# A change to a kernel

A Trainium2 kernel in raw Bass. Each change is traced through the code before it is run; then its result is given, and at the end why.

## The inputs

From the reference program:

~~~python
D_MODEL = 1024
BATCH = 1
SEQ = 512
DEPTH = 2
RET_HEADS = 4
RET_QK_DIM = 128
RET_V_DIM = 256
RET_QK_W = RET_HEADS * RET_QK_DIM
RET_V_W = RET_HEADS * RET_V_DIM
RET_CHUNK = 128
ROPE_BASE = 10000.0
POOL_WINDOWS = (2, 4, 8, 16)
POOL_GROUPS = 4
POOL_GROUP_DIM = D_MODEL // 8
POOL_W = POOL_GROUPS * POOL_GROUP_DIM
N_BRANCH = 2
IN_W = 2 * RET_QK_W + 2 * RET_V_W + POOL_W + N_BRANCH * D_MODEL
IN_SPLITS = (RET_QK_W, 2 * RET_QK_W, 2 * RET_QK_W + RET_V_W, 2 * RET_QK_W + 2 * RET_V_W,
             2 * RET_QK_W + 2 * RET_V_W + POOL_W, 2 * RET_QK_W + 2 * RET_V_W + POOL_W + D_MODEL)
N_EXPERTS = 16
N_GROUPS = 4
EXPERTS_PER_GROUP = N_EXPERTS // N_GROUPS
TOP_K = 2
D_EXPERT = D_MODEL // 2
MOE_BLOCK = 256
EPS = 1e-6
kernel_name = "hybrid_retention_pool_grouped_moe_adaln"
_drawn_inputs = setup_inputs
def setup_inputs(seed: int = 0) -> dict:
    key = jax.random.key(seed)
    ks = jax.random.split(key, 20)
    f32 = jnp.float32
    nrm = lambda k, shape, sc: jax.random.normal(k, shape, f32) * sc
    return {
        "x": nrm(ks[0], (BATCH, SEQ, D_MODEL), 1.0),
        "c": nrm(ks[1], (BATCH, D_MODEL), 1.0),
        "w_ada": nrm(ks[2], (DEPTH, D_MODEL, 6 * D_MODEL), 0.5 * D_MODEL ** -0.5),
        "b_ada": nrm(ks[3], (DEPTH, 6 * D_MODEL), 0.02),
        "norm1_g": 1.0 + nrm(ks[4], (DEPTH, D_MODEL), 0.02),
        "norm2_g": 1.0 + nrm(ks[5], (DEPTH, D_MODEL), 0.02),
        "w_in": nrm(ks[6], (DEPTH, D_MODEL, IN_W), D_MODEL ** -0.5),
        "w_ret_o": nrm(ks[7], (DEPTH, RET_V_W, D_MODEL), RET_V_W ** -0.5),
        "pool_w": nrm(ks[8], (DEPTH, POOL_GROUPS, POOL_GROUP_DIM, POOL_GROUP_DIM), POOL_GROUP_DIM ** -0.5),
        "pool_scale": 1.0 + nrm(ks[9], (DEPTH, POOL_W), 0.1),
        "w_pool_o": nrm(ks[10], (DEPTH, POOL_W, D_MODEL), POOL_W ** -0.5),
        "w_out": nrm(ks[11], (DEPTH, D_MODEL, D_MODEL), D_MODEL ** -0.5),
        "w_router": nrm(ks[12], (D_MODEL, N_EXPERTS), D_MODEL ** -0.5),
        "b_router": nrm(ks[13], (N_EXPERTS,), 0.01),
        "w_e_gate": nrm(ks[14], (DEPTH, N_EXPERTS, D_MODEL, D_EXPERT), D_MODEL ** -0.5),
        "w_e_up": nrm(ks[15], (DEPTH, N_EXPERTS, D_MODEL, D_EXPERT), D_MODEL ** -0.5),
        "w_e_down": nrm(ks[16], (DEPTH, N_EXPERTS, D_EXPERT, D_MODEL), D_EXPERT ** -0.5),
        "final_g": 1.0 + nrm(ks[17], (D_MODEL,), 0.02),
    }
def setup_inputs(seed=0):
    import zlib
    import numpy as np
    out = dict(_drawn_inputs(seed))
    spreads = {}
    factors = {}
    for name, (base, spread) in spreads.items():
        noise = np.random.default_rng([zlib.crc32(name.encode()), seed]).standard_normal(out[name].shape)
        drawn = base * np.exp(spread * noise) if base else spread * noise
        out[name] = __import__('jax').numpy.asarray(drawn.astype(out[name].dtype))
    for name, factor in factors.items():
        out[name] = (out[name] * factor).astype(out[name].dtype)
    return out
~~~

## The kernel

This version passes the check below. Parts that the changes do not touch are left out, as marked.

~~~python
from contextlib import ExitStack
import numpy as np
import concourse.bass as bass
from concourse import mybir
F32 = mybir.dt.float32
F32R = mybir.dt.float32r
I32 = mybir.dt.int32
ALU = mybir.AluOpType
ACT = mybir.ActivationFunctionType
AX = mybir.AxisListType.X
P = 128
D = 1024
T = 512
DEPTH = 2
NT = T // P
HEADS = 4
DK = 128
DV = 256
WINDOWS = (2, 4, 8, 16)
NE = 16
NG = 4
EPS = 1e-6
CAP = 128
# ... lines 24 to 38 left out
RAW_SLOTS = 8
W_SLOTS = 4
# ... lines 41 to 61 left out
STREAM = layer_stream()
RAW_OF_W = {s[1]: r for r, s in enumerate(STREAM) if s[0] == "w"}
# ... lines 64 to 91 left out
def constants():
# ... lines 93 to 101 left out
    put("iota", np.tile(i, (P, 1)))
    diag, diag0, off = np.zeros((P, 4, P)), np.zeros((P, 4, 16)), np.zeros((P, 4, 16))
    for g, w in enumerate(WINDOWS):
        a = np.zeros((2 * P, 2 * P))
        for s in range(2 * P):
            lo = max(s + 1 - w, 0)
# ... lines 108 to 128 left out
    both = np.stack([np.concatenate([cos, cos], 1), np.concatenate([-sin, sin], 1)])
    return np.ascontiguousarray(both.reshape(2, NT, P, DK).transpose(2, 0, 1, 3).astype(np.float32))
def build(nc, w, x_in, c_in, consts, rotary, ada_rows, pool_w, pool_scale, final_g, out):
# ... lines 132 to 134 left out
    y_rows = nc.dram_tensor("y_rows", (2 * T, D), F32, kind="Internal").ap()
    h_tiles = h_rows.rearrange("(j t p) d -> t p j d", j=2, t=NT)
    y_tiles = y_rows.rearrange("(j t p) d -> t p j d", j=2, t=NT)
    with ExitStack() as ctx:
        def sem(name):
            return ctx.enter_context(nc.semaphore(name))
        at = (nc.sbuf_base + 63) // 64 * 64
        def region(kib):
            nonlocal at
            at += int(kib * 1024)
            return at - int(kib * 1024)
        def sb(name, shape, dtype, offset):
            return nc.alloc_sbuf_tensor_at(name, shape, dtype, offset=offset)
        raw = sb("raw", [P, RAW_SLOTS, 1024], F32, region(32))
        w_hi = sb("w_hi", [P, W_SLOTS, 1024], F32R, region(16))
# ... lines 150 to 155 stand in the diff
        q_rot = sb("q_rot", [P, NT, 512], F32, A)
        k_rot = sb("k_rot", [P, NT, 512], F32, A + 8192)
        qT = sb("qT", [P, HEADS, T], F32, A + 16384)
        kT = sb("kT", [P, HEADS, T], F32, A + 24576)
        yT_hi = sb("yT_hi", [P, 8, T], F32R, A)
        yT_lo = sb("yT_lo", [P, 8, T], F32R, A + 16384)
        xgT_hi = sb("xgT_hi", [P, 2, D], F32R, A + 8192)
        xgT_lo = sb("xgT_lo", [P, 2, D], F32R, A + 16384)
# ... lines 164 to 170 stand in the diff
        first_part = sb("first_part", [P, 4, 512], F32, A + 20480)
        o_hot = sb("o_hot", [P, 8, P], F32, A)
        o_x = sb("o_x", [P, D], F32, A + 4096)
        o_xT = sb("o_xT", [P, 8, P], F32, A + 8192)
        o_w = sb("o_w", [P, 1024], F32, A + 12288)
        o_sig = sb("o_sig", [P, 2, 256], F32, A + 16384)
# ... lines 177 to 179 left out
        B = region(16)
# ... lines 181 to 183 left out
        y_out = sb("y_out", [P, 2, D], F32, B)
# ... lines 185 to 213 left out
        def small(name, n, dtype=F32):
            return sb(name, [P, n], dtype, region(((n * 4 + 63) // 64) * 64 / 1024))
        router_at = B + 8192
        def router_small(name, n, dtype=F32):
            nonlocal router_at
            router_at += (n * 4 + 63) // 64 * 64
            return sb(name, [P, n], dtype, router_at - (n * 4 + 63) // 64 * 64)
# ... lines 221 to 237 left out
        probs = router_small("probs", 64)
        s4 = router_small("s4", 16)
        s4b = router_small("s4b", 16)
        rt = router_small("rt", 128)
        pairs = router_small("pairs", 96)
        lg_parts = router_small("lg_parts", T)
# ... lines 244 to 249 stand in the diff
        pos = router_small("pos", 80)
        ovn = router_small("ovn", 16)
        ovc = router_small("ovc", 32)
        ovd = router_small("ovd", 32)
        slotf = small("slotf", 8)
        posk = router_small("posk", 8)
# ... lines 256 to 259 left out
        ov_base = small("ov_base", 1)
# ... lines 261 to 267 left out
        def k(name):
            o, n = CONST_AT[name]
            return const[:, o:o + n]
        ps = ctx.enter_context(nc.psum_tensor("ps", [P, 8, 512], F32))
        ident = k("ident")
# ... lines 273 to 281 left out
        unit_free = sem("unit_free")
# ... lines 283 to 312 left out
        x_final = sem("x_final")
# ... lines 314 to 324 left out
        row_stored = [sem(f"row_stored{i}") for i in range(2)]
# ... lines 326 to 348 left out
        hidT_hi_ready = sem("hidT_hi_ready")
        hidT_lo_ready = sem("hidT_lo_ready")
# ... lines 351 to 356 stand in the diff
        ov_y = sem("ov_y")
        norm_done = sem("norm_done")
# ... lines 359 to 365 left out
        def w_done(l, q):
            return l * PROD + (q + 1 + W_SLOTS)
        def acc_value(l, g, t):
            return l * (4 * NGROUP) + (4 * g + t + 1 + 4)
# ... lines 370 to 375 stand in the diff
        def _(sp):
            def load(piece, s, used):
                sp.wait_ge(raw_used, used)
                if piece in UNUSED:
                    sp.sem_inc(landed[s], 16)
                    return
                sp.dma_start(raw[:, s], w[bass.ds(piece, 1)].rearrange("o p n -> (o p) n")).then_inc(landed[s], 16)
            def first_load(piece):
                if piece >= RAW_SLOTS:
                    sp.wait_ge(first_used, piece - RAW_SLOTS + 1)
                sp.dma_start(raw[:, piece % RAW_SLOTS], w[bass.ds(piece, 1)].rearrange("o p n -> (o p) n")
# ... lines 387 to 392 stand in the diff
            for piece in (PRE, PRE + 1, *range(PRE - ADA_PIECES, PRE), PRE + 2, PRE + 3):
# ... lines 394 to 397 left out
                first_load(piece)
# ... lines 399 to 406 stand in the diff
                        sp.wait_ge(w_used, w_done(l, MIX - 1))
                    else:
                        sp.wait_ge(logits_ready, l + 1)
                    first = PRE + RAW_MIX + RAW_SLOTS + 4 * i
                    sp.dma_start(ahead[:, 4 * i:4 * i + 4], w[bass.ds(l * RAW + first, 4)].rearrange("o p n -> p o n")
                                 ).then_inc(ahead_landed[i], 16)
                for s in range(RAW_SLOTS):
                    first = PRE + RAW_MIX + RAW_SLOTS + AHEAD + s
# ... lines 415 to 420 stand in the diff
            sp.wait_ge(out_stored, 16 * NT)
        def overflow_blocks(eng, l):
            apart(eng)
            start = eng.value_load(ov_range[0:1, 0:1], min_val=0, max_val=DEPTH * NOV)
# ... lines 425 to 430 left out
        def _(act):
# ... lines 432 to 436 left out
            act.dma_start(first_bias[0:1], ada_rows[0:4, 0:512].unsqueeze(0)).then_inc(first_rows_landed, 16)
# ... lines 438 to 443 left out
            def hi(l, q, r):
                act.wait_ge(landed[r % RAW_SLOTS], land_value(l, r))
                act.wait_ge(w_used, l * PROD + (q + 1))
                act.activation(w_hi[:, q % W_SLOTS], raw[:, r % RAW_SLOTS], ACT.Copy).then_inc(w_hi_ready, 1)
            def row_deviations(t):
                act.activation(squares[:], x[:, t], ACT.Square, accum_out=x_ss[:, t:t + 1])
                act.drain()
                act.activation(x_std[:, t:t + 1], x_ss[:, t:t + 1], ACT.Sqrt, bias=k("eps"),
                               scale=1.0 / D).then_inc(x_std_ready, 1)
# ... lines 453 to 460 left out
            def full_deviation(t):
                act.activation(x_std[:, t:t + 1], x_ss[:, t:t + 1], ACT.Sqrt, bias=x_ms0[:, t:t + 1],
                               scale=1.0 / D).then_inc(x_std_ready, 1)
            def x_copy(l, t, halves=(0, 1)):
                for j in halves:
                    n = 2 * t + j
                    act.wait_ge(unit_ready, unit_value(l, "h2", n))
                    act.activation(hT[:, 4 * j:4 * j + 4, t * P:(t + 1) * P],
                                   ps[:, 4 + (UNIT0["h2"] + n) % 2].rearrange("p (a b) -> p a b", a=4),
                                   ACT.Copy).then_inc(unit_free, 1)
            def last_parts_copy(l):
                act.wait_ge(parts_ready, l * 2 + 2)
                act.activation(lg_parts[:, 3 * P:T], ps[:, 1, 0:P], ACT.Copy).then_inc(parts_copied, 1)
            def unit_hi_half(l, name, n, dst, scale=1.0):
                act.wait_ge(unit_ready, unit_value(l, name, n))
                bank = 4 + (UNIT0[name] + n) % 2
                act.activation(dst, ps[:, bank].rearrange("p (a b) -> p a b", a=4) if len(dst.shape) == 3 else ps[:, bank],
                               ACT.Copy, scale=scale).then_inc(unit_hi, 1)
# ... lines 479 to 481 left out
            def retention_head(l, h):
                for n in range(3):
                    i = 3 * h + n
                    act.wait_ge(kv_used, l * 12 + (i + 1 + 2))
                    act.activation(state[:, n], kv_sum[:, n], ACT.Copy, scale=GAMMA_C[h]).then_inc(state_ready, 1)
# ... lines 487 to 502 left out
            def read_group(l, g):
                name = NAMES[g]
                for t in range(NT):
                    if name == "k":
                        copy_rows(l, "k", t)
                    elif name in ("v0", "v1"):
                        half = int(name[1])
                        acc_wait(l, g, t)
                        for j in range(2):
                            h = 2 * half + j
                            last = act.activation(y[:, t, h * DV:(h + 1) * DV], ps[:, t, j * DV:(j + 1) * DV],
                                                  ACT.Copy, scale=k("vscale")[:, h:h + 1])
                        last.then_inc(acc_free, 1)
                    elif name == "u":
# ... lines 517 to 520 left out
                        act.activation(u[:, t], ps[:, t], ACT.Copy).then_inc(acc_free, 1)
# ... lines 522 to 528 left out
                    elif name in ("ar0", "ar1"):
                        acc_wait(l, g, t)
                        if name == "ar1":
                            act.wait_ge(merged_add, l * 8 + (t + 1))
# ... lines 533 to 538 stand in the diff
                    head_deviations(l, 1)
                elif name == "R1":
                    for b in range(4, 8):
                        merged_high(l, b)
            def copy_rows(l, name, t):
# ... lines 544 to 546 left out
                act.activation(dst, ps[:, t], ACT.Copy).then_inc(acc_free, 1)
            def merged_high(l, b):
                act.wait_ge(merged_add, l * 8 + (b + 1))
                act.activation(hT_hi[:, b], merged[:, b // 4, b % 4], ACT.Copy).then_inc(merged_hi, 1)
            def during(l, name, j):
                if name == "q":
                    copy_rows(l, "q", j)
                elif name in ("v0", "v1"):
                    which, dst = ("q", qT) if name == "v0" else ("k", kT)
                    act.wait_ge(unit_ready, unit_value(l, which, j))
                    act.activation(dst[:, :, j * P:(j + 1) * P],
                                   ps[:, 4 + (UNIT0[which] + j) % 2].rearrange("p (a b) -> p a b", a=HEADS),
                                   ACT.Copy).then_inc(unit_free, 1)
# ... lines 560 to 569 left out
            def expert(l, e):
                E = l * NE + e
                q0 = l * PROD + e * EXP
                odd = e % 2
                last = e == NE - 1
                def hi_e(n):
# ... lines 576 to 582 left out
                    act.activation(w_hi[:, n % W_SLOTS], expert_piece(e, n), ACT.Copy).then_inc(w_hi_ready, 1)
                def sig(half):
                    act.wait_ge(w_used, q0 + (MIX + 4 * half + 4 + W_SLOTS))
                    act.activation(tmp[:, half, 0:256], ps[:, half, 0:256], ACT.Silu).then_inc(act_sig, 1)
                def hidT(half):
                    act.wait_ge(hidT_ready, E * 2 + (half + 1))
                    act.activation(hidT_hi[:, 256 * half:256 * half + 256], ps[:, 6 + half, 0:256],
                                   ACT.Copy).then_inc(hidT_hi_ready, 1)
# ... lines 591 to 608 left out
            def gathered_hi(E, slot):
                for j in range(2):
                    act.wait_ge(xgT_ready, E * 2 + (j + 1 + 2))
                    act.activation(xgT_hi[:, slot, 512 * j:512 * j + 512], ps[:, 4 + j], ACT.Copy).then_inc(xgT_hi_ready, 1)
            def first_row_copy(a):
                act.wait_ge(first_sum, a + 1)
                dst = (shift_row, scale_row)[a // 2]
                act.activation(dst[:, 512 * (a % 2):512 * (a % 2) + 512], ps[:, 4 + a], ACT.Copy).then_inc(first_copied, 1)
# ... lines 617 to 636 left out
            for l in range(DEPTH):
                if l:
                    for t in range(NT):
                        act.wait_ge(x_final, l * NT + (t + 1))
# ... lines 641 to 670 left out
                for e in range(NE):
                    if e == NE - 1:
                        act.wait_ge(ov_count_ready, l + 1)
                        before, count = overflow_blocks(act, l)
                    expert(l, e)
                with act.If(count > 0):
                    apart(act)
                    with act.Fori(0, count) as slot:
                        b = slot + before
# ... lines 680 to 682 left out
                        one.then_inc(ov_step, 1)
                        act.wait_ge(ov_y, b * 16 + 16)
# ... lines 685 to 698 stand in the diff
        @block.vector
        def _(v):
            v.sem_inc(raw_used, PRE + RAW_SLOTS)
            v.sem_inc(y_copied, 1)
# ... lines 703 to 716 left out
            v.tensor_copy(cond_wide[:], cond[:].unsqueeze(2).broadcast_to([P, 8, 32])).then_inc(cond_ready, 1)
            def lo(l, q, r):
                v.wait_ge(w_hi_ready, l * PROD + (q + 1))
                v.tensor_tensor(w_lo[:, q % W_SLOTS], raw[:, r % RAW_SLOTS], w_hi[:, q % W_SLOTS],
                                ALU.subtract).then_inc(raw_used, 1)
            def ada_products(j, slot, acc):
                for i in range(2):
# ... lines 724 to 731 left out
                    last = v.drain()
# ... lines 733 to 754 left out
            def inverse_deviation(before, t):
                v.wait_ge(x_std_ready, before + (t + 1))
                v.reciprocal(x_rs[:, t:t + 1], x_std[:, t:t + 1])
                v.drain()
            def first_tile_half(half):
# ... lines 760 to 764 left out
                v.tensor_tensor(h_nat[:, 0, cols], h_nat[:, 0, cols], shift_row[:, cols],
                                ALU.add).then_inc(h_ready if half else h1_half, 1)
            def norm_tile(l, which, name, t):
                if t == 0 and (l or which):
                    v.wait_ge(norm_rows, l * 64 + 32 * which)
                if t >= 2 and which == 0:
                    v.wait_ge(unit_ready, unit_value(l, name, 2 * (t - 2) + 1))
                h = h2[t] if which else h_nat[:, t % 2]
                inverse_deviation(l * 8 + 4 * which, t)
                v.scalar_tensor_tensor(h[:, 0:D], x[:, t], x_rs[:, t:t + 1], scale_row[:], ALU.mult, ALU.mult)
                v.drain()
                v.tensor_tensor(h[:, 0:D], h[:, 0:D], shift_row[:], ALU.add).then_inc(h_ready, 1)
            def norm_lo(l, name, t):
                for j in range(2):
                    unit_lo_half(l, name, 2 * t + j, hT_hi, hT_lo, t, j)
# ... lines 780 to 790 left out
            def read_group(l, g):
                name = NAMES[g]
                for t in range(NT):
                    if name in ("g0", "g1"):
                        pair = int(name[1])
# ... lines 796 to 827 left out
            def retention_pair(l, h0):
# ... lines 829 to 846 left out
                def y_tiles(h, part, bank):
# ... lines 848 to 925 left out
            def ada_pieces(l, q):
                for a, j in ada_pieces_at(q):
# ... lines 928 to 933 left out
                    last = ada_products(j, r % RAW_SLOTS, a % 2)
                    if j == ADA_PIECES - 1:
                        last.then_inc(ada_mac, 1)
            def tt(dst, a, b, op):
                one = v.tensor_tensor(dst, a, b, op)
                v.drain()
                return one
# ... lines 941 to 946 left out
            def route_tokens(l):
# ... lines 948 to 970 left out
                v.tensor_tensor(lg3, lg3, wide(r1[:]), ALU.subtract).then_inc(max_off, 1)
# ... lines 972 to 990 left out
                v.tensor_tensor(chosen[:], hots[:, 0:64], hots[:, 64:128], ALU.add).then_inc(chosen_ready, 1)
# ... lines 992 to 1004 left out
                    one = v.tensor_scalar(hot0[:, t], k("iota"), pos[:, NE * t:NE * t + 1], chosen_f[:, NE * t:NE * t + 1],
                                          ALU.is_equal, ALU.mult)
                one.then_inc(hot0_ready, 1)
                v.tensor_tensor(h2[NT - 1][:], h2[NT - 1][:], shift_row[:], ALU.add).then_inc(h_ready, 1)
                both_chosen(posk, pos[:, 0:64])
                lo(l, MIX, RAW_MIX)
                for j in range(2):
# ... lines 1012 to 1017 stand in the diff
                gathered_lo(l * NE, 0, [1])
                for q in range(2, W_SLOTS):
# ... lines 1020 to 1025 stand in the diff
                for level in range(2, LEVELS):
                    v.scalar_tensor_tensor(ovn[:], pos[:, 64:80], float(level * CAP), ovn[:], ALU.is_gt, ALU.add)
                    v.drain()
                tt(ov_range_f[:, 0:1], ov_range_f[:, 0:1], ov_range_f[:, 1:2], ALU.add)
                v.tensor_reduce(ov_range_f[:, 1:2], ovn[:], AX, ALU.add)
# ... lines 1031 to 1066 left out
            def gathered_lo(E, slot, halves=(0, 1)):
                for j in halves:
                    v.wait_ge(xgT_hi_ready, E * 2 + (j + 1))
                    cols = slice(512 * j, 512 * j + 512)
                    v.tensor_tensor(xgT_lo[:, slot, cols], ps[:, 4 + j], xgT_hi[:, slot, cols],
                                    ALU.subtract).then_inc(xgT_lo_ready, 1)
            def expert(l, e):
                E = l * NE + e
                q0 = l * PROD + e * EXP
                odd = e % 2
                last = e == NE - 1
                def lo_e(n):
                    v.wait_ge(w_hi_ready, q0 + (MIX + n + 1))
                    v.tensor_tensor(w_lo[:, n % W_SLOTS], expert_piece(e, n), w_hi[:, n % W_SLOTS],
                                    ALU.subtract).then_inc(raw_used, 1)
                def hidden(half):
                    v.wait_ge(act_sig, E * 2 + (half + 1))
                    v.tensor_tensor(hid[:, 256 * half:256 * half + 256], tmp[:, half, 0:256], ps[:, half, 256:512],
                                    ALU.mult).then_inc(hid_ready, 1)
                def hidT(half):
                    v.wait_ge(hidT_hi_ready, E * 2 + (half + 1))
                    cols = slice(256 * half, 256 * half + 256)
                    v.tensor_tensor(hidT_lo[:, cols], ps[:, 6 + half, 0:256], hidT_hi[:, cols],
                                    ALU.subtract).then_inc(hidT_lo_ready, 1)
# ... lines 1091 to 1108 stand in the diff
                lo_e(8)
                lo_e(9)
# ... lines 1111 to 1114 left out
                if not last:
                    lo_e(12)
                    gathered_lo(E + 1, 1 - odd, [0])
                    lo_e(13)
                    gathered_lo(E + 1, 1 - odd, [1])
# ... lines 1120 to 1135 stand in the diff
                inverse_deviation(DEPTH * 8, t)
                v.scalar_tensor_tensor(x[:, t], x[:, t], x_rs[:, t:t + 1], scale_row[:], ALU.mult,
                                       ALU.mult).then_inc(norm_done, 1)
            for l in range(DEPTH):
                if l == 0:
# ... lines 1141 to 1151 left out
                    lo(0, 3, RAW_OF_W[3])
                    unit_lo_half(0, "h1", 1, hT_hi, hT_lo, 0, 1)
                    for t in range(1, NT):
                        norm_tile(0, 0, "h1", t)
                        norm_lo(0, "h1", t)
# ... lines 1157 to 1172 stand in the diff
                    ada_pieces(l, q)
                    if LAST[NAMES[g]] == q:
# ... lines 1175 to 1192 left out
                for e in range(NE):
                    if e == NE - 1:
                        before, count = overflow_blocks(v, l)
                    expert(l, e)
# ... lines 1197 to 1202 stand in the diff
                        for j in range(2):
                            for t in range(NT):
                                one = v.tensor_scalar(o_hot[:, 4 * j + t], k("iota"), ov_base[:, 0:1],
                                                      slotf[:, 4 * j + t:4 * j + t + 1], ALU.add, ALU.is_equal)
                        v.drain()
                        v.tensor_scalar(ov_base[:], ov_base[:], float(CAP), None, ALU.add).then_inc(ov_step, 1)
                        v.wait_ge(ov_step, b * OV_STEPS + 2)
                        v.tensor_scalar(o_idx_any[:], ps[:, 6, 0:1], -1.0, 0.0, ALU.add, ALU.max)
                        v.tensor_scalar(o_idx[:], ps[:, 6, 0:1], -1.0, None, ALU.add).then_inc(ov_step, 1)
# ... lines 1212 to 1222 left out
                        v.wait_ge(ov_step, b * OV_STEPS + 16)
                        v.tensor_copy(o_hidT[:], ps[:, 6].rearrange("p (a b) -> p a b", a=4)).then_inc(ov_step, 1)
# ... lines 1225 to 1241 stand in the diff
            pe.sem_inc(xgT_ready, 2)
            def three_passes(dst, a_hi, a_lo, b_hi, b_lo, start, stop):
# ... lines 1244 to 1246 left out
            def product(l, g, j, t):
# ... lines 1248 to 1251 left out
                if t == 0:
                    pe.wait_ge(raw_used, raw_value(l, RAW_OF_W[q]))
                if j == 0:
                    pe.wait_ge(acc_free, l * (4 * NGROUP) + (4 * g + t + 1))
                for i in range(2):
                    cols = slice(t * P, (t + 1) * P)
                    first, last = j == 0 and i == 0, j == n - 1 and i == 1
# ... lines 1259 to 1298 left out
            def group_tile(l, g, t):
                for j in range(GROUPS[g][1]):
                    if l == 0 and g == 0 and t == 0 and j == 1:
                        first_fold(3)
                    if l == 0 and g == 0 and t == 0 and j == 2:
                        norm_transposes_half(1)
                        pe.wait_ge(unit_free, unit_value(l, "h1", 1) + 2)
# ... lines 1306 to 1351 left out
            def retention_pair(l, h0):
# ... lines 1353 to 1365 left out
                def y_tiles(h, part, bank):
# ... lines 1367 to 1415 left out
            def first_rows_selected(l):
                pe.wait_ge(hot0_ready, l + 1)
                for t in range(NT):
                    pe.wait_ge(h_ready, l * 8 + (4 + t + 1))
                    for c in range(8):
                        j, i = divmod(c, 4)
                        one = pe.matmul(ps[:, 4 + j, i * P:(i + 1) * P], h2[t][:, c * P:(c + 1) * P], hot0[:, t],
# ... lines 1423 to 1428 stand in the diff
                    for t in range(NT):
# ... lines 1430 to 1440 left out
            def expert(l, e):
                E = l * NE + e
# ... lines 1443 to 1445 left out
                last = e == NE - 1
                def halves_ready(n):
                    pe.wait_ge(raw_used, r0 + (PRE + RAW_MIX + n + 1 + RAW_SLOTS))
                def gate_up(n):
                    half, j = n // 4, n % 4
                    halves_ready(n)
                    if j % 2 == 0:
                        pe.wait_ge(xgT_lo_ready, E * 2 + (j // 2 + 1))
# ... lines 1454 to 1459 left out
                def down(n):
                    j = n - 8
                    halves_ready(n)
                    if j == 0:
                        pe.wait_ge(y_copied, E + 1)
                    if j % 2 == 0:
                        pe.wait_ge(hidT_lo_ready, E * 2 + (j // 2 + 1))
# ... lines 1467 to 1474 left out
                def hidden_transposes(half):
                    pe.wait_ge(hid_ready, E * 2 + (half + 1))
# ... lines 1477 to 1519 left out
            for l in range(DEPTH):
                pe.wait_ge(y_copied, l * NE + 1)
                if l:
                    norm_transposes(l, 0)
                for t in range(NT):
                    pe.wait_ge(unit_free, unit_value(l, "h1", 2 * t + (1 if t or l else 0)) + 2)
                    group_tile(l, 0, t)
                for g in range(1, NGROUP - 1):
                    if NAMES[g] == "ap1":
                        pe.wait_ge(norm_pack_landed, l * 16 + 16)
                        pe.transpose(ps[:, 6, 96:112], norm_pack[:], ident[0:16, 0:16]).then_inc(norm_cols_ready, 1)
# ... lines 1531 to 1559 left out
                for e in range(NE):
                    if e == NE - 1:
                        pe.wait_ge(ov_count_ready, l + 1)
                        before, count = overflow_blocks(pe, l)
                    expert(l, e)
                with pe.If(count > 0):
                    pe.wait_ge(y_copied, l * NE + (NE + 1))
                    apart(pe)
                    with pe.Fori(0, count) as slot:
# ... lines 1569 to 1579 left out
                        for n in range(EXP):
# ... lines 1581 to 1587 left out
                            for i in range(2):
# ... lines 1589 to 1591 left out
                                                   start=n % 4 == 0 and i == 0, stop=n % 4 == 3 and i == 1)
                                else:
# ... lines 1594 to 1599 stand in the diff
            def add_load(a_all):
                src = ada_rows[bass.ds(4 + a_all, 1)].rearrange("o (a i n) -> (o i) a n", a=2, i=4)
# ... lines 1602 to 1613 left out
            def expert(l, e):
                E = l * NE + e
# ... lines 1616 to 1622 stand in the diff
            for l in range(DEPTH):
                pool.wait_ge(x_final, l * NT + NT)
                apart(pool)
# ... lines 1626 to 1652 left out
                for half in range(2):
                    pool.wait_ge(merged_ready, l * 8 + (4 * half + 4))
                    apart(pool)
                    pool.dma_start(x[:, 2 * half:2 * half + 2].rearrange("p t d -> p (t d)"),
                                   x_state[:, half * 2 * D:(half + 1) * 2 * D]).then_inc(x_back[half], 16)
                for t in range(NT):
                    pool.wait_ge(h_ready, l * 8 + (4 + t + 1))
                    apart(pool)
                    pool.dma_start(h_tiles[t], h2[t][:].unsqueeze(1).broadcast_to([P, 2, D])).then_inc(row_stored[t % 2], 16)
# ... lines 1662 to 1664 left out
                apart(pool)
                broadcast_rows(gate_row, l * NADA + 6, gate_landed)
                if l < DEPTH - 1:
# ... lines 1668 to 1674 stand in the diff
                for e in range(1, XG_SLOTS):
                    gather(l, e)
                for e in range(NE):
                    if e == NE - 1:
                        pool.wait_ge(ov_count_ready, l + 1)
                        before, count = overflow_blocks(pool, l)
# ... lines 1681 to 1687 stand in the diff
                        pool.wait_ge(ov_step, b * OV_STEPS + 3)
                        e = pool.value_load(ov_expert[0:1, bass.ds(slot, 1)], min_val=0, max_val=NE - 1)
                        apart(pool)
                        pool.indirect_dma_start(o_x[:], None, h_rows, bass.IndirectOffsetOnAxis(ap=o_idx_any[:, 0:1], axis=0)
                                                ).then_inc(ov_x, 16)
                        for n in range(EXP):
                            pool.wait_ge(ov_step, b * OV_STEPS + (5 + n if n < 8 else 17 + n - 8))
                            apart(pool)
                            pool.dma_start(o_w[:], w[bass.ds(l * RAW + e * EXP + (PRE + RAW_MIX + n), 1)].rearrange("o p n -> (o p) n")
                                           ).then_inc(ov_w, 16)
                        pool.wait_ge(ov_step, b * OV_STEPS + OV_STEPS)
                        apart(pool)
# ... lines 1700 to 1705 stand in the diff
            pool.dma_start(scale_row[:], final_g.broadcast_to([P, D])).then_inc(norm_rows, 16)
# ... lines 1707 to 1784 left out
~~~

## The check

Each version is built for the chip and then run in the instruction-level simulator with its race detector on. The run must end, and the outputs must be finite and agree with the reference within bounds. A version can fail by a data race, a semaphore race, a deadlock, NaN or inf, wrong values, a read of memory that it has not written, or a refusal by the build. The simulator fills memory that was never written with NaN and refuses most reads of bytes that still belong to an earlier tile.

## Change 1, to the kernel above

~~~diff
--- before.py
+++ after.py
@@ -150,6 +150,7 @@
         w_lo = sb("w_lo", [P, W_SLOTS, 1024], F32R, region(16))
         hT_hi = sb("hT_hi", [P, 8, T], F32R, region(16))
         hT_lo = sb("hT_lo", [P, 8, T], F32R, region(16))
+        hT_at = at - 32 * 1024
         hT = sb("hT", [P, 8, T], F32, at - 32 * 1024)
         ahead = sb("ahead", [P, AHEAD, 1024], F32, at - 32 * 1024)
         A = region(32)
@@ -164,7 +165,11 @@
         hid = sb("hid", [P, 512], F32, A + 24576)
         hidT_hi = sb("hidT_hi", [P, 512], F32R, A + 26624)
         hidT_lo = sb("hidT_lo", [P, 512], F32R, A + 28672)
-        y_pair = sb("y_pair", [P, NT, 2, D], F32, A)
+        pair_early = sb("pair_early", [P, 2, 2, D], F32, hT_at)
+        pair_2 = sb("pair_2", [P, 2, D], F32, A)
+        pair_3 = [sb(f"pair_3{j}", [P, D], F32, A + 8192 + 8192 * j) for j in range(2)]
+        hot_last = sb("hot_last", [P, NT, P], F32, A + 30720)
+        slot_last = sb("slot_last", [P, NT, P], F32, A + 24576)
         cond_wide = sb("cond_wide", [P, 8, 32], F32, A)
         first_bias = sb("first_bias", [P, 4, 512], F32, A + 4096)
         first_gain = sb("first_gain", [P, 2, 512], F32, A + 12288)
@@ -244,6 +249,12 @@
         r1 = router_small("r1", 4)
         top = router_small("top", 8)
         wts = small("wts", 8)
+        w_early = small("w_early", 8)
+        w_block = small("w_block", 8)
+        in_block = small("in_block", 8)
+        w_last = router_small("w_last", 4)
+        w_slots = router_small("w_slots", 8)
+        w_both = router_small("w_both", 8)
         hots = router_small("hots", 128)
         chosen = router_small("chosen", 64, F32R)
         chosen_f = router_small("chosen_f", 64)
@@ -351,6 +362,13 @@
         y_copied = sem("y_copied")
         ov_count_ready = sem("ov_count_ready")
         pair_in = [sem(f"pair_in{i}") for i in range(NT)]
+        y_filled = sem("y_filled")
+        hot_last_ready = sem("hot_last_ready")
+        hot_last_turned = sem("hot_last_turned")
+        slot_last_ready = sem("slot_last_ready")
+        z_half = sem("z_half")
+        last_added = sem("last_added")
+        ov_pair = sem("ov_pair")
         ov_step = sem("ov_step")
         ov_w = sem("ov_w")
         ov_x = sem("ov_x")
@@ -370,6 +388,13 @@
         def unit_value(l, name, n):
             return l * NUNIT + (UNIT0[name] + n + 1)
         OV_STEPS = 22
+        STORED = (32 + 16 * (NE // 2), 32 + 16 * (NE // 2 - 1))
+        PAIR_DMAS = (16, 16, 16, 32)
+        ADD_BANK = (0, 4, 6, 2)
+        def pair(t, j):
+            if t < 2:
+                return pair_early[:, t, j]
+            return pair_2[:, j] if t == 2 else pair_3[j][:]
         def apart(eng):
             eng.sem_inc(steps, 1)
         @block.sync
@@ -387,6 +412,14 @@
                              ).then_inc(landed[piece % RAW_SLOTS], 16)
             def x_load(t):
                 sp.dma_start(x[:, t], x_in[:, t * D:(t + 1) * D]).then_inc(x_landed[t], 16)
+            def pairs_load(l):
+                for p in range(2):
+                    sp.wait_ge(row_stored[p], (l + 1) * STORED[p])
+                for t in range(2):
+                    sp.dma_start(pair_early[:, t], y_tiles[t]).then_inc(pair_in[t], 16)
+                sp.dma_start(pair_2[:], y_tiles[2]).then_inc(pair_in[2], 16)
+                for j in range(2):
+                    sp.dma_start(pair_3[j][:], y_tiles[3][:, j]).then_inc(pair_in[3], 16)
             for piece in range(PRE - ADA_PIECES):
                 first_load(piece)
             x_load(0)
@@ -399,8 +432,7 @@
             for l in range(DEPTH):
                 for r in range(0 if l else RAW_SLOTS, RAW_MIX + RAW_SLOTS):
                     if l and r == W_SLOTS:
-                        for t in range(NT):
-                            sp.wait_ge(pair_in[t], l * 16)
+                        pairs_load(l - 1)
                     load(l * RAW + PRE + r, r % RAW_SLOTS, l * RAW + PRE + r + 1)
                 for i in (1, 0):
                     if i:
@@ -415,6 +447,7 @@
                     load(l * RAW + first, s, l * RAW + (first + 1 - AHEAD))
                 for r in range(RAW_MIX + AHEAD + 2 * RAW_SLOTS, RAW):
                     load(l * RAW + PRE + r, r % RAW_SLOTS, l * RAW + PRE + r + 1)
+            pairs_load(DEPTH - 1)
             for t in range(NT):
                 sp.wait_ge(norm_done, t + 1)
                 sp.dma_start(out[t * P:(t + 1) * P], x[:, t]).then_inc(out_stored, 16)
@@ -533,6 +566,10 @@
                         act.activation(sig_ret[:, t], ps[:, t], ACT.Sigmoid).then_inc(acc_free, 1)
             def misc(l, name):
                 if name == "u":
+                    if l == 0:
+                        for t in range(NT):
+                            act.dma_start(y_tiles[t], x_in[:, t * D:(t + 1) * D].unsqueeze(1).broadcast_to([P, 2, D])
+                                          ).then_inc(y_filled, 16)
                     retention_pair(l, 0)
                     retention_pair(l, 2)
                     head_deviations(l, 0)
@@ -685,14 +722,12 @@
                 act.nop()
                 act.activation(spare[:], k("eps"), ACT.Sqrt)
                 if l < DEPTH - 1:
-                    for q in range(W_SLOTS):
+                    for q in range(W_SLOTS - 1):
                         hi(l + 1, q, RAW_OF_W[q])
-                for p in range(2):
-                    act.wait_ge(row_stored[p], l * 160 + 160)
-                apart(act)
-                for t in range(NT):
-                    act.dma_start(y_pair[:, t], y_tiles[t]).then_inc(pair_in[t], 16)
-                apart(act)
+                act.wait_ge(hot_last_turned, l + 1)
+                act.activation(slot_last[:], ps[:, 4].rearrange("p (a b) -> p a b", a=NT), ACT.Copy).then_inc(slot_last_ready, 1)
+                if l < DEPTH - 1:
+                    hi(l + 1, W_SLOTS - 1, RAW_OF_W[W_SLOTS - 1])
             for t in range(NT):
                 act.wait_ge(x_final, DEPTH * NT + (t + 1))
                 row_deviations(t)
@@ -1012,6 +1047,7 @@
                     for t in range(NT):
                         one = v.tensor_scalar(hot[:, j, t], k("iota"), posk[:, 4 * j + t:4 * j + t + 1], None, ALU.is_equal)
                 one.then_inc(hot_ready, 1)
+                pair_weights()
                 gathered_lo(l * NE, 0, [0])
                 lo(l, MIX + 1, RAW_MIX + 1)
                 overflow_count()
@@ -1020,6 +1056,20 @@
                     lo(l, MIX + q, RAW_MIX + q)
                 v.wait_ge(idx_sum, l + 1)
                 v.tensor_scalar(idx[:], ps[:, 6, 496:512], -1.0, None, ALU.add).then_inc(idx_ready, 1)
+            def pair_weights():
+                v.tensor_scalar(w_slots[:], posk[:], float(CAP), None, ALU.is_lt)
+                v.drain()
+                tt(w_slots[:], w_slots[:], wts[:], ALU.mult)
+                tt(w_both[:].unsqueeze(2), w_slots[:].unsqueeze(2),
+                   hots[:].rearrange("p (s e) -> p s e", e=NE)[:, :, NE - 1:NE], ALU.mult)
+                v.tensor_tensor(w_early[:], w_slots[:], w_both[:], ALU.subtract)
+                tt(w_last[:], w_both[:, 0:4], w_both[:, 4:8], ALU.add)
+            def last_hot(l):
+                for t in range(NT):
+                    at_last = NE * t + NE - 1
+                    one = v.tensor_scalar(hot_last[:, t], k("iota"), pos[:, at_last:at_last + 1], w_last[:, t:t + 1],
+                                          ALU.is_equal, ALU.mult)
+                one.then_inc(hot_last_ready, 1)
             def overflow_count():
                 v.tensor_scalar(ovn[:], pos[:, 64:80], float(CAP), None, ALU.is_gt)
                 v.drain()
@@ -1091,18 +1141,23 @@
                 def rows_out(before, half):
                     if half == 0:
                         v.wait_ge(w_used, l * PROD + (MIX + EXP * before + EXP + W_SLOTS))
-                        v.wait_ge(row_stored[before % 2], l * 160 + (before // 2) * 16 + 32)
+                        v.wait_ge(row_stored[before % 2], l * STORED[before % 2] + (before // 2) * 16 + 32)
                     cols = slice(512 * half, 512 * half + 512)
                     one = v.tensor_tensor(y_out[:, before % 2, cols], ps[:, 2 + half], gate_row[:, cols], ALU.mult)
                     if half == 1:
                         one.then_inc(y_copied, 1)
+                    elif before == NE - 1:
+                        one.then_inc(z_half, 1)
                 lo_e(4)
+                if last:
+                    rows_out(e - 1, 0)
+                    rows_out(e - 1, 1)
                 lo_e(5)
-                if e:
+                if e and not last:
                     rows_out(e - 1, 0)
                 hidden(0)
                 lo_e(6)
-                if e:
+                if e and not last:
                     rows_out(e - 1, 1)
                 lo_e(7)
                 hidT(0)
@@ -1120,16 +1175,22 @@
                     lo_e(14)
                     lo_e(15)
                 if last:
+                    last_hot(l)
+                    for t in range(2):
+                        combine(l, t)
                     rows_out(e, 0)
                     rows_out(e, 1)
+            def weighted_pair(t, weights, parts=(0, 1)):
+                for j in parts:
+                    v.scalar_tensor_tensor(x[:, t], pair(t, j), weights[:, 4 * j + t:4 * j + t + 1], x[:, t], ALU.mult, ALU.add)
+                    v.drain()
             def combine(l, t, parts=(0, 1)):
-                if 0 in parts:
-                    v.wait_ge(pair_in[t], l * 16 + 16)
-                    v.scalar_tensor_tensor(x[:, t], y_pair[:, t, 0], wts[:, t:t + 1], x[:, t], ALU.mult, ALU.add)
-                    v.drain()
-                if 1 in parts:
-                    v.scalar_tensor_tensor(x[:, t], y_pair[:, t, 1], wts[:, 4 + t:5 + t], x[:, t], ALU.mult,
-                                           ALU.add).then_inc(x_final, 1)
+                v.wait_ge(pair_in[t], (l + 1) * PAIR_DMAS[t])
+                weighted_pair(t, w_early, parts)
+            def last_add(l, t):
+                v.wait_ge(last_added, l * NT + (t + 1))
+                v.tensor_tensor(x[:, t].rearrange("p (h n) -> p h n", h=2), ps[:, ADD_BANK[t]:ADD_BANK[t] + 2],
+                                x[:, t].rearrange("p (h n) -> p h n", h=2), ALU.add).then_inc(x_final, 1)
             def normed_output(t):
                 if t == 0:
                     v.wait_ge(norm_rows, DEPTH * 64 - 16)
@@ -1157,16 +1218,24 @@
                     v.drain()
                     v.sem_inc(x_final, NT)
                 else:
-                    combine(l - 1, 0)
-                    combine(l - 1, 1, (0,))
+                    lo(l, 0, RAW_OF_W[0])
+                    last_add(l - 1, 0)
+                    last_add(l - 1, 1)
                     norm_tile(l, 0, "h1", 0)
-                    combine(l - 1, 1, (1,))
+                    lo(l, 1, RAW_OF_W[1])
+                    lo(l, 2, RAW_OF_W[2])
                     norm_lo(l, "h1", 0)
-                    for t in range(1, NT):
-                        norm_tile(l, 0, "h1", t)
-                        if t + 1 < NT:
-                            combine(l - 1, t + 1)
-                        norm_lo(l, "h1", t)
+                    lo(l, 3, RAW_OF_W[3])
+                    combine(l - 1, 2)
+                    norm_tile(l, 0, "h1", 1)
+                    last_add(l - 1, 2)
+                    norm_lo(l, "h1", 1)
+                    combine(l - 1, 3)
+                    norm_tile(l, 0, "h1", 2)
+                    last_add(l - 1, 3)
+                    norm_lo(l, "h1", 2)
+                    norm_tile(l, 0, "h1", 3)
+                    norm_lo(l, "h1", 3)
                 for q in range(LAST["O0"] + 1):
                     g, j = piece_at(q)
                     during(l, NAMES[g], j)
@@ -1197,6 +1266,8 @@
                 with v.If(count > 0):
                     overflow_tables(l)
                     v.wait_ge(w_used, l * PROD + (PROD + W_SLOTS))
+                    for t in range(2, NT):
+                        v.wait_ge(pair_in[t], (l + 1) * PAIR_DMAS[t])
                     apart(v)
                     with v.Fori(0, count) as slot:
                         b = slot + before
@@ -1225,17 +1296,27 @@
                         v.wait_ge(ov_step, b * OV_STEPS + 21)
                         v.tensor_tensor(o_y[:, 0:512], ps[:, 2], gate_row[:, 0:512], ALU.mult)
                         v.tensor_tensor(o_y[:, 512:1024], ps[:, 3], gate_row[:, 512:1024], ALU.mult).then_inc(ov_step, 1)
-                        v.wait_ge(ov_y, b * 16 + 16)
+                        v.wait_ge(ov_pair, b * 80 + 80)
+                        v.tensor_scalar(w_block[:], slotf[:], ov_base[:, 0:1], None, ALU.is_lt)
+                        v.tensor_scalar(in_block[:], slotf[:], float(CAP), ov_base[:, 0:1], ALU.add, ALU.is_ge)
+                        v.drain()
+                        tt(w_block[:], w_block[:], in_block[:], ALU.mult)
+                        tt(w_block[:], w_block[:], wts[:], ALU.mult)
+                        for t in range(NT):
+                            weighted_pair(t, w_block)
                 v.nop()
-                if l < DEPTH - 1:
-                    for q in range(W_SLOTS):
-                        lo(l + 1, q, RAW_OF_W[q])
-                v.nop()
-            for t in range(NT + 1):
-                if t < NT:
-                    combine(DEPTH - 1, t)
-                if t:
-                    normed_output(t - 1)
+            last = DEPTH - 1
+            combine(last, 2)
+            last_add(last, 0)
+            last_add(last, 1)
+            combine(last, 3, (0,))
+            normed_output(0)
+            combine(last, 3, (1,))
+            last_add(last, 2)
+            normed_output(1)
+            last_add(last, 3)
+            normed_output(2)
+            normed_output(3)
         @block.tensor
         def _(pe):
             pe.sem_inc(w_used, W_SLOTS)
@@ -1423,6 +1504,20 @@
                                         start=t == 0 and i == 0, stop=t == NT - 1, skip_group_check=True)
                         if t == NT - 1 and i == 3:
                             one.then_inc(xgT_ready, 1)
+            def last_rows_added(l):
+                pe.wait_ge(hot_last_ready, l + 1)
+                for t in range(NT):
+                    one = pe.transpose(ps[:, 4, t * P:(t + 1) * P], hot_last[:, t], ident)
+                one.then_inc(hot_last_turned, 1)
+                pe.wait_ge(slot_last_ready, l + 1)
+                pe.wait_ge(z_half, l + 1)
+                for t in range(NT):
+                    for half in range(2):
+                        if t == 0 and half == 1:
+                            pe.wait_ge(y_copied, l * NE + (NE + 1))
+                        one = pe.matmul(ps[:, ADD_BANK[t] + half], slot_last[:, t], y_out[:, (NE - 1) % 2, 512 * half:512 * half + 512],
+                                        start=True, stop=True)
+                    one.then_inc(last_added, 1)
             def row_ids(l):
                 pe.wait_ge(hot_ready, l + 1)
                 for j in range(2):
@@ -1594,6 +1689,7 @@
                                     mm = pe.matmul(ps[:, 2 + i], o_hidT[:, n - 8], piece, start=n == 8, stop=n == 11)
                             mm.then_inc(ov_step, 1)
                 pe.nop()
+                last_rows_added(l)
         @block.gpsimd
         def _(pool):
             pool.dma_start(const[:], consts).then_inc(consts_landed, 16)
@@ -1616,7 +1712,11 @@
                 if e + XG_SLOTS < NE:
                     pool.wait_ge(xgT_ready, E * 2 + 4)
                     gather(l, e + XG_SLOTS)
+                if e == NE - 1:
+                    return
                 pool.wait_ge(y_copied, E + 2)
+                if E == 0:
+                    pool.wait_ge(y_filled, 16 * NT)
                 pool.indirect_dma_start(y_rows, bass.IndirectOffsetOnAxis(ap=idx[:, e:e + 1], axis=0), y_out[:, e % 2], None,
                                         bounds_check=2 * T - 1, oob_is_err=False).then_inc(row_stored[e % 2], 16)
             pool.wait_ge(ada_add_clear, 1)
@@ -1668,7 +1768,7 @@
                     broadcast_rows(shift_row, l * NADA + 8, norm_rows)
                     broadcast_rows(scale_row, l * NADA + 10, norm_rows)
                 for p in range(2):
-                    pool.wait_ge(row_stored[p], l * 160 + 32)
+                    pool.wait_ge(row_stored[p], l * STORED[p] + 32)
                 pool.wait_ge(idx_ready, l + 1)
                 pool.wait_ge(xgT_ready, l * NE * 2 + 4)
                 apart(pool)
@@ -1681,7 +1781,7 @@
                     expert(l, e)
                 with pool.If(count > 0):
                     for p in range(2):
-                        pool.wait_ge(row_stored[p], l * 160 + 160)
+                        pool.wait_ge(row_stored[p], (l + 1) * STORED[p])
                     apart(pool)
                     with pool.Fori(0, count) as slot:
                         b = slot + before
@@ -1700,6 +1800,13 @@
                         pool.indirect_dma_start(y_rows, bass.IndirectOffsetOnAxis(ap=o_idx[:, 0:1], axis=0), o_y[:], None,
                                                 bounds_check=2 * T - 1, oob_is_err=False).then_inc(ov_y, 16)
                         pool.wait_ge(ov_y, b * 16 + 16)
+                        apart(pool)
+                        for t in range(2):
+                            pool.dma_start(pair_early[:, t], y_tiles[t]).then_inc(ov_pair, 16)
+                        pool.dma_start(pair_2[:], y_tiles[2]).then_inc(ov_pair, 16)
+                        for j in range(2):
+                            pool.dma_start(pair_3[j][:], y_tiles[3][:, j]).then_inc(ov_pair, 16)
+                        pool.wait_ge(ov_pair, b * 80 + 80)
                 apart(pool)
                 pool.nop()
             pool.wait_ge(norm_rows, DEPTH * 64 - 32)
~~~

### Trace

1. The hunks, in order.
- SBUF: `pair_early` at `hT_at`; `pair_2`, `pair_3`, `hot_last`, `slot_last` in A; `y_pair` goes.
- Small buffers: `w_early`, `w_block`, `in_block` in `small`; `w_last`, `w_slots`, `w_both` in `router_small`.
- Seven semaphores; constants `STORED`, `PAIR_DMAS`, `ADD_BANK`; helper `pair`.
- SP: `pairs_load`, before r == 4 of layer 1 and after the last load.
- ACT: fills `y_rows` from `x_in`; tail copies bank 4 to `slot_last`; pair DMAs go.
- Vector: `pair_weights`, `last_hot`, reordered `rows_out`, early `combine`, `last_add`, moved `lo`, overflow weighting, new final sequence.
- PE: `last_rows_added`, banks 0 to 7.
- Pool: no scatter for expert 15, a `y_filled` wait, new thresholds, pair reloads per overflow block.

2. Bytes in A. `pair_2` is 0..8192. `pair_3[0]` is 8192..12288, which is `xgT_hi` slot 0; `pair_3[1]` is 16384..20480, which is `xgT_lo` slot 0. Expert 15 is odd and uses slot 1 (12288..16384 and 20480..24576). `hid` is 24576..26624, `hidT_*` ends at 30720, and `hot_last` is 30720..32768. Can the loads hit a live operand during expert 15? SP first waits for expert 14's store, which follows `y_copied` and `w_used` of all its products. Slot 0 is dead by then, and no printed expert-phase name lies in 0..8192.

3. `pair_early` is 16384 bytes over `hT_hi` and `ahead[0:4]`. Those ahead pieces belong to expert 0 and are long consumed. The next `hT_hi` write comes from ACT after `unit_ready`, hence after `h_ready` of the new layer, after Vector's combines. No overlap in time.

4. Store counts. Parity 0 gets two h stores (32) and eight scatters (128), 160. Parity 1 gets 32 and seven scatters, 144. `STORED` is (160, 144). `rows_out(15)` waits for 7*16+32 = 144, the store of expert 13, which used the same `y_out` slot. `rows_out(14)` waits for 144 on parity 0, experts 0..12. For layer 1 the base is 160 or 144. `pair_in[3]` receives two DMAs, 32 per layer, and is waited at 32 and 64. `ov_pair` receives five DMAs, 80 per block. All agree.

5. Could early `combine(l, 0)` in expert 15 hang? It waits for `pair_in`, from SP. SP must first load r = 0..3 of the next layer; r = 3 needs pieces up to n = 7 of expert 15, and `lo_e(7)` precedes it on Vector. Pool's scatter of 14 needs `y_copied` = 16 from `rows_out(14)`, now after `lo_e(4)`. That piece's high half requires `w_used` beyond expert 14's products, so the wait in `rows_out(14)` is already met. No cycle.

6. Tail handshake. Vector raises `hot_last_ready`; PE transposes into bank 4 and raises `hot_last_turned`; ACT copies and raises `slot_last_ready`; PE multiplies. ACT issues `hi(l+1, 0..2)` first, whose pieces SP loads without any later Vector step. Vector's `lo(l, 0)` needs only the first. `hi(l+1, 3)` follows the copy, and `lo(l, 3)` stands after `norm_lo(0)`. PE's first group needs all four, and Vector issues all before waiting for anything of tile 1 from PE. Closed.

7. PSUM. Tile 0 uses banks 0,1; tile 1 uses 4,5; tile 2 uses 6,7; tile 3 uses 2,3. Bank 4 is overwritten after `slot_last_ready`. Bank 2 still holds expert 15's product when tile 3 arrives? `y_copied` at t == 0, half == 1 closes it. The first matmul reads half 0 of `y_out`, covered by `z_half`. Banks 0,1 and 6,7 were read by `hidden` and `hidT`, whose results PE waited for.

8. Next-layer writes into those banks. Tile 0's transposes use banks 4,5 after `h_ready`, after `last_add(1)`. Group 0 tile 2 goes to bank 2, which holds tile 3's sum; `unit_free` for h1 tile 2 comes with `norm_lo(2)`, after `last_add(3)`. Tiles 0 and 1 were added before `norm_tile(0)`. The two-engine bank rule of the Trainium skill's PSUM page is kept.

9. ACT waits `x_final` per tile. Formerly 2 increments preceded `norm_lo(0)`, 3 preceded `norm_lo(1)`, 4 preceded `norm_lo(2)`. The new sequence gives the same, so ACT's half-printed order meets no new cycle. Each `combine` ends in a drain before `last_add` reads x, which meets the same-engine read-after-write warning on the VectorE page.

10. Arithmetic. `hots` viewed as (s e) has s = 4j+t, matching `posk` and `wts`. `w_early` excludes slots at or above 128 and expert 15; `w_last` sums both choices. `hot_last[token, slot]` transposed gives [slot, token], and the matmul yields token rows of fp32 weighted `y_out`. x and the two-bank PSUM view are both [128, 2, 512], with one PSUM input.

11. Does weight 0 meet NaN? Rows of expert 15 are no longer scattered, but `y_filled` (64) puts finite x in all 1024 rows before the first scatter. Empty slots of `y_out` now enter a product; their source is `gather`, left out. The kernel already transposes those whole tiles, and no printed line shows them unwritten. `wts` is computed in left-out lines; its place before `pair_weights` cannot be seen.

12. Overflow. Vector waits for `pair_in` 2 and 3 before `o_hot` overwrites `pair_2`; Pool reloads all pairs after each block, so later `combine` reads valid early rows. After the increment `ov_base` is base+128, so `slotf < ov_base` and `slotf + 128 >= ov_base` select exactly this block. `hot_last` and `y_out` must survive the block; offsets of three o_ buffers are left out, while the printed ones stop at 18432.

13. `y_out` slot 1 is read by PE for tiles 2 and 3 while Vector may write `h_nat` after only two additions. `h_nat`'s address is left out; nothing printed puts it in B. ACT writes of group rows come after PE's later products, which complete in order.

14. The name `pair` in Vector's `read_group` is local to that function, as is `y_tiles` inside `retention_pair`; ACT's fill sees the DRAM view. New operands are legal: GpSimd touches no PSUM.

15. Weighing: no printed line gives a fault. The riskiest new access is SP's load of `pair_2` and `pair_3` during expert 15, closed by the `row_stored` waits at `(l + 1) * STORED[p]` and slot parity. The unseen addresses are the remaining doubt. The forecast is a pass.

Verdict before the run: it passes the check (chance of passing: 77 in 100).

### Result

The version passed the check. It also gave the right result on a Trainium2 chip.

## Why change 1 passed

A near version failed with a data race:

~~~text
PsumBankConflict: PSUM bank conflict (core 0): PE WRITE(ps) and the earlier DVE READ(ps) both use PSUM bank 4, partitions 0-31, and nothing orders them: the earlier instruction is DVE instruction #778 and engine PE is only synchronized with DVE instructions through #777.
Prior Instruction I-5929 : DVE TensorTensor wait:S[last_added]>=2 out=[dt.float32@x_91_set+1024:[[4096, 128], [1, 1024]]] in=[dt.float32@ps_set+2048:[[4096, 128], [1, 1024]], dt.float32@x_91_set+1024:[[4096, 128], [1, 1024]]] op=AluOpType.add  update:S[x_final]++1
[cut]
~~~

From that version to this one:

~~~diff
--- before.py
+++ after.py
@@ -1221,10 +1221,10 @@
                     lo(l, 0, RAW_OF_W[0])
                     last_add(l - 1, 0)
+                    last_add(l - 1, 1)
+                    norm_tile(l, 0, "h1", 0)
                     lo(l, 1, RAW_OF_W[1])
-                    norm_tile(l, 0, "h1", 0)
-                    last_add(l - 1, 1)
                     lo(l, 2, RAW_OF_W[2])
+                    norm_lo(l, "h1", 0)
                     lo(l, 3, RAW_OF_W[3])
-                    norm_lo(l, "h1", 0)
                     combine(l - 1, 2)
                     norm_tile(l, 0, "h1", 1)
~~~

The tightest place is the PSUM reuse at the layer boundary. `ADD_BANK = (0, 4, 6, 2)` puts tile 1's sum in banks 4 and 5, and the h1 units are turned in those two banks as well (`4 + (UNIT0[name] + n) % 2`). The last Vector instruction of `norm_tile(l, 0, "h1", 0)` raises `h_ready`, which lets PE start them. Here `last_add(l - 1, 1)` stands before that `norm_tile`, so the increment follows the read of the banks in Vector order.

The near version had `norm_tile` first and `last_add(l - 1, 1)` after it. Its message fits: DVE #778 waits `S[last_added]>=2`, which is 0 * 4 + (1 + 1), reads `ps_set+2048` (2048 / 512 = bank 4) and adds to `x_91_set+1024`, tile 1. PE was synchronized only through #777, likely the instruction that raises `h_ready`. The PE write is not named by line; a transpose of h1 tile 0 is likely, as its lines are left out.

The deciding rule is the PSUM page's: two engines on one bank and quadrant must be ordered. The message applies it. Tile 3's sum in banks 2 and 3 is read before `norm_lo(l, "h1", 2)`, ahead of group 0's tile 2.

The trace in hindsight. The forecast was right. Step 8 decides it: tile 0's transposes come "after h_ready, after last_add(1)", exactly the order the near version lacked. Step 12 is false in "offsets of three o_ buffers are left out": at least four are used without a printed offset, `o_y`, `o_hidT`, `o_idx` and `o_idx_any`. Step 6 is false in "before waiting for anything of tile 1 from PE": `last_add(l - 1, 1)` waits for PE's sum of tile 1 before `lo(l, 1)`, `lo(l, 2)` and `lo(l, 3)` are issued; there is still no cycle there, since PE forms that sum in `last_rows_added`, before the next layer's first group. Step 5's "high half requires w_used" for an expert piece rested on left-out lines, as did step 11 on `gather` and `wts`, step 12 on overflow offsets and step 13 on `h_nat`. The pass settles these doubts for the path that was run; whether an overflow block ran is not shown. The trace did not ask whether ACT's first group copies could reach `pair_2` or `pair_3` in A before `combine(l - 1, 2)` and `combine(l - 1, 3)`; that destination is left out.

To carry over. When a change parks new results in PSUM banks that the next phase reuses, find the exact increment that releases the next writer and check that every read of those banks stands before it on the reading engine.
